# A change to a kernel

A Trainium2 kernel in Tile. Each change is traced through the code before it is run; then its result is given, and at the end why.

## The inputs

From the reference program:

~~~python
D_MODEL = 1024
BATCH = 1
SEQ = 256
DEPTH = 1
MEM_LEN = 256
CHUNK = 128
SG_GROUPS = 8
SG_GROUP_DIM = 64
SG_WIDTH = SG_GROUPS * SG_GROUP_DIM
MLA_HEADS = 8
MLA_NOPE = 64
MLA_ROPE = 32
MLA_V = 64
MLA_QK = MLA_NOPE + MLA_ROPE
MLA_Q_RANK = 384
MLA_KV_RANK = 256
MLA_WIDTH = MLA_HEADS * MLA_V
MEM_HEADS = 4
MEM_HEAD_DIM = 128
MEM_WIDTH = MEM_HEADS * MEM_HEAD_DIM
N_BRANCH = 3
D_FF = 2816
ROPE_BASE = 10000.0
EPS = 1e-6
Q_BLOCK = 128
NEG = -1e30
COL_U = 0
COL_V = COL_U + SG_WIDTH
COL_CQ = COL_V + SG_WIDTH
COL_CKV = COL_CQ + MLA_Q_RANK
COL_KR = COL_CKV + MLA_KV_RANK
COL_QM = COL_KR + MLA_ROPE
COL_GATE = COL_QM + MEM_WIDTH
IN_COLS = COL_GATE + N_BRANCH * D_MODEL
GRID_W = 64
CTX_LEN = 256
N_MIXERS = 2
CONV_WIDTH = 3
GLA_HEADS = 4
GLA_DK_TOT = D_MODEL // 2
GLA_DV_TOT = D_MODEL
GLA_DK = GLA_DK_TOT // GLA_HEADS
GLA_DV = GLA_DV_TOT // GLA_HEADS
GLA_GATE_RANK = 16
GLA_TAU = 16.0
GLA_CHUNK = 64
D_FF_2 = -(-8 * D_MODEL // (3 * 256)) * 256
N_ADA = 6
def setup_inputs(seed=0):
    out = dict(first_inputs(seed))
    for name, value in second_inputs(seed + 1).items():
        if name != "x":
            out[name + "_2"] = value
    return out
def setup_inputs(seed=0):
    import zlib
    import numpy as np
    out = dict(_drawn_inputs(seed))
    spreads = {}
    factors = {'b_gate': 8.0,
     'sg_ln_g': 28.644,
     'sg_ln_b': 64.0,
     'mla_cq_norm': 8.0,
     'mla_ckv_norm': 8.0,
     'mla_q_norm': 8.0,
     'mla_k_norm': 8.0,
     'mem_norm': 8.0,
     'mem_q_norm': 8.0,
     'mem_k_norm': 8.0,
     'ffn2_norm': 3.046,
     'ada_b_2': 3.959,
     'norm1_g_2': 5.463,
     'norm2_g_2': 64.0,
     'final_g_2': 7.825,
     'sg_b': 5.055}
    for name, (base, spread) in spreads.items():
        noise = np.random.default_rng([zlib.crc32(name.encode()), seed]).standard_normal(out[name].shape)
        drawn = base * np.exp(spread * noise) if base else spread * noise
        out[name] = __import__('jax').numpy.asarray(drawn.astype(out[name].dtype))
    for name, factor in factors.items():
        out[name] = (out[name] * factor).astype(out[name].dtype)
    return out
~~~

## The kernel

This version passes the check below. Parts that the changes do not touch are left out, as marked.

~~~python
from contextlib import ExitStack
import concourse.bass as bass
import concourse.tile as tile
from concourse import mybir
from concourse._compat import with_exitstack
from concourse.masks import make_identity
F32 = mybir.dt.float32
F32R = mybir.dt.float32r
I32 = mybir.dt.int32
AF = mybir.ActivationFunctionType
ALU = mybir.AluOpType
AX = mybir.AxisListType
PSUM = bass.MemoryType.PSUM
T = 256
D = 1024
KD = 8
FF = 2816
KF = 22
EPS = 1e-6
NEG = -1e30
H = 8
QK = 96
MH = 4
ROPE_INV = [
# ... lines 25 to 27 left out
TWO_PI_PARTS = (6.28125, 0.00193023681640625, 5.066394805908203e-06, 3.968374073792802e-09)
_ROUND = 12582912.0
WR = 5
WARM = (9, 8)
class Unit:
    def __init__(self, weights, pe, before=None, uses=()):
        self.weights, self.pe, self.before, self.uses = weights, pe, before, uses
        self.urgent = False
@with_exitstack
def block_kernel(ctx: ExitStack, tc: tile.TileContext, A: dict, out: bass.AP):
    nc = tc.nc
    act = nc.scalar.activation
    tt = nc.vector.tensor_tensor
    stt = nc.vector.scalar_tensor_tensor
# ... lines 42 to 44 left out
    ADD, SUB, MUL, MAX = ALU.add, ALU.subtract, ALU.mult, ALU.max
    ctx.enter_context(tc.manual_schedule())
    pers = ctx.enter_context(tc.tile_pool(name="pers", bufs=1))
    wp = ctx.enter_context(tc.tile_pool(name="wp", bufs=3))
    sm = ctx.enter_context(tc.tile_pool(name="sm", bufs=2))
    ps = ctx.enter_context(tc.tile_pool(name="ps", bufs=8, space=PSUM))
    def bank(shape):
        return ps.tile(shape, F32, tag="bank", name="bank")
    def small(n, tag, bufs=2):
        return sm.tile([128, n], F32, tag=tag, name=tag, bufs=bufs)
    M = (slice(0, 128), slice(128, 256))
    def wsrc(w, k0, k1, c0, c1):
        return w[128 * k0:128 * k1, c0:c1].rearrange("(k p) f -> p k f", p=128)
    class Weight:
        def __init__(self, src, a, b, gain=None):
            self.src, self.a, self.b, self.gain = src, a, b, gain
        def load(self):
            if self.src is None:
                return
            self.raw = wp.tile([128, self.a, self.b], F32, tag="raw", name="raw")
            nc.sync.dma_start(self.raw, self.src)
        def split(self):
# ... lines 67 to 69 left out
            self.hi = wp.tile([128, a, self.b], F32R, tag="whi", name="whi")
            self.lo = wp.tile([128, a, self.b], F32R, tag="wlo", name="wlo")
# ... lines 72 to 87 left out
    def mm3(o, sh, sl, mh, ml, start, stop):
        mm(o, sh, mh, start=start, stop=False)
        mm(o, sh, ml, start=False, stop=False)
        mm(o, sl, mh, start=False, stop=stop)
    def kouter(groups, mh, ml, n, ks=None):
        for k in (range(n) if ks is None else ks):
            for p, w, cs in groups:
                mm3(p, w.hi[:, k, cs], w.lo[:, k, cs], mh(k), ml(k), k == 0, k == n - 1)
    def tokmajor(p, sh, sl, w, t, k0, n, cs=slice(None)):
        s = slice(128 * t, 128 * t + 128)
        for k in range(k0, k0 + w.a):
            wh, wl = w.hi[:, k - k0, cs], w.lo[:, k - k0, cs]
            mm(p, sh(k)[:, s], wh, start=(k == 0), stop=False)
            mm(p, sh(k)[:, s], wl, start=False, stop=False)
            mm(p, sl(k)[:, s], wh, start=False, stop=(k == n - 1))
    sides = []
    state = {"split": 0, "load": 0, "real": 0}
    def side(g):
        sides.append(g)
        return g
    def wait(n):
        for _ in range(n):
            yield
    def step_sides():
        for g in list(sides):
            try:
                next(g)
            except StopIteration:
                sides.remove(g)
    def finish(g):
        for _ in g:
            pass
        if g in sides:
            sides.remove(g)
    def loads(n):
        while state["load"] < min(n, len(stream)):
            stream[state["load"]].load()
            state["load"] += 1
    def splits(limit):
        while state["split"] < len(stream):
            w = stream[state["split"]]
            real = isinstance(w, Weight)
            if real and state["real"] >= limit:
                return
            state["split"] += 1
            state["real"] += real
            yield from w.split()
            loads(state["split"] + 3)
    def plan(units):
        real = []
        for n, u in enumerate(units):
            stream.extend(u.weights)
            real.extend(w for w in u.weights if isinstance(w, Weight))
            for w in (*u.weights, *u.uses):
                w.until = n
            u.last = len(real)
        for n, u in enumerate(units):
            u.free = next((i for i, w in enumerate(real) if w.until > n), len(real))
    def run(units):
        for u in units:
            if u.before is not None:
                u.before()
            finish(splits(u.last))
            post = None
            gen = u.pe(*[w for w in u.weights if isinstance(w, Weight)])
            for r in gen:
                if r is not None:
                    post = r
                else:
                    step_sides()
            if u.urgent and post is not None:
                for _ in post:
                    pass
                post = None
            jobs = [j for j in (splits(u.free + 3), post) if j is not None]
            while jobs:
                for j in list(jobs):
# ... lines 165 to 169 left out
    ident = pers.tile([128, 128], F32, name="ident")
    make_identity(nc, ident)
    ones = pers.tile([128, 128], F32, name="ones")
    nc.vector.memset(ones, 1.0)
    warm = small(1, "warm", 1)
    act(warm, ones[:, 0:1], AF.Silu)
    def rsqrt(dst, ssum, n, scale):
        a, h, t = small(n, "rq_a"), small(n, "rq_h"), small(n, "rq_t")
        i = sm.tile([128, n], I32, tag="rq_i", name="rq_i")
        ts(a, ssum, scale, EPS, op0=MUL, op1=ADD)
        ts(i, a.bitcast(I32), 1, None, op0=ALU.arith_shift_right)
        ts(h, a, -0.5, None, op0=MUL)
        ts(dst.bitcast(I32), i, -1, 0x5F3759DF, op0=MUL, op1=ADD)
        for _ in range(3):
            tt(t, dst, dst, op=MUL)
            tt(t, t, h, op=MUL)
            stt(dst, t, 1.5, dst, op0=ADD, op1=MUL)
    xT = pers.tile([128, KD, T], F32, name="xT")
    NX = T + 2
    X = {}
    def xparts():
        X["h"] = pers.tile([128, KD, NX], F32R, tag="xhi", name="xhi")
        X["l"] = pers.tile([128, KD, NX], F32R, tag="xlo", name="xlo")
    def parts_of(h, l, n=T):
        return (lambda k: h[:, k, 0:n]), (lambda k: l[:, k, 0:n])
    def feed(rows):
        for k, g in rows:
            act(X["h"][:, k, 0:T], xT[:, k, :], AF.Copy, scale=g)
        yield
        for k, g in rows:
            stt(X["l"][:, k, 0:T], xT[:, k, :], g, X["h"][:, k, 0:T].bitcast(F32), op0=MUL, op1=SUB)
        for k, g in rows:
            if k == 0:
                X["sq"] = sm.tile([128, T], F32, tag="sqacc", name="sqacc")
                act(X["sq"], xT[:, k, :], AF.Square)
            else:
                sq = sm.tile([128, T], F32, tag="sq", name="sq")
# ... lines 207 to 209 left out
    def norm_col():
        pc = bank([128, 2])
        for t in range(2):
            mm(pc[:, t:t + 1], X["sq"][:, 128 * t:128 * t + 128], ones[:, 0:1], start=True, stop=True)
        rc = small(2, "rcol")
        rsqrt(rc, pc, 2, 1.0 / D)
        X["rc"] = rc
        X["rw"] = []
        for t in range(2):
            rw = sm.tile([128, 128], F32, tag="rw", name="rw")
            ts(rw, ones, rc[:, t:t + 1], None, op0=MUL)
            X["rw"].append(rw)
    def norm_row(half=False):
        pb = bank([128, T])
        for t in range(2):
            mm(pb[:, 128 * t:128 * t + 128], X["rw"][t], ident, start=True, stop=True)
        X["rb"] = sm.tile([128, T], F32, tag="rb", name="rb", bufs=1)
        act(X["rb"], pb, AF.Copy)
        if half:
            X["rh"] = sm.tile([128, T], F32, tag="rh", name="rh", bufs=1)
            act(X["rh"], pb, AF.Copy, scale=0.5)
    def bc2(ap, n=2):
        return ap.unsqueeze(1).to_broadcast([128, n, T])
    prow = pers.tile([128, 128], F32, name="prow")
    prow2 = pers.tile([40, 128], F32, name="prow2")
    pcol = pers.tile([128, 128], F32, name="pcol")
    pcol2 = pers.tile([128, 40], F32, name="pcol2")
    silc = pers.tile([128, 8], F32, name="silc")
    COL = {}
    at = 0
    VECS = (("mix_norm", 8), ("mem_norm", 8), ("ffn2_norm", 8), ("norm1_g_2", 8), ("norm2_g_2", 8),
# ... lines 241 to 245 left out
    NROW = at
    def load_params():
        for name, n in VECS:
            src = A[name]
            if name == "sg_b":
                src = src[0]
            elif name == "conv_w_2":
                src = src[0].rearrange("t (n p) -> (t n) p", p=128)
            else:
                src = src[0].rearrange("(n p) -> n p", p=128)
            nc.gpsimd.dma_start(prow[COL[name]:COL[name] + n, :], src)
        nc.gpsimd.dma_start(prow2, A["ada_b_2"][0, 0:5120].rearrange("(n p) -> n p", p=128))
    def params():
        pt = bank([128, NROW])
        nc.tensor.transpose(pt, prow[:NROW, :], ident[:NROW, :NROW])
        nc.vector.tensor_copy(pcol[:, 0:NROW], pt)
        pt = bank([128, 40])
        nc.tensor.transpose(pt, prow2, ident[:40, :40])
        nc.vector.tensor_copy(pcol2, pt)
        act(silc, pcol[:, COL["c_2"]:COL["c_2"] + 8], AF.Silu)
    def col(name, i=0):
        return pcol[:, COL[name] + i:COL[name] + i + 1]
    adac = pers.tile([128, 40], F32, name="adac")
    ACC = {}
    class Ada:
        def __init__(self, c, k2):
            self.c, self.k2 = c, k2
        def load(self):
            self.raw = wp.tile([128, 2, 1024], F32, tag="raw", name="araw")
            nc.sync.dma_start(self.raw, wsrc(A["ada_w_2"][0], 2 * self.k2, 2 * self.k2 + 2,
                                             1024 * self.c, 1024 * self.c + 1024))
        def split(self):
            for j in range(2):
                k = 2 * self.k2 + j
                if k == 0:
                    if "done" in ACC:
                        finish(ACC["done"])
                    ACC["a"] = sm.tile([128, 1024], F32, tag="adacc", name="adacc", bufs=1)
# ... lines 284 to 289 left out
        def done(self, acc):
            yield from wait(8)
            if self.c < 5:
                part = small(8, "adp")
# ... lines 294 to 306 left out
    g1p = pers.tile([128, 8], F32, name="g1p")
    g2p = pers.tile([128, 8], F32, name="g2p")
    stage = {}
    def open_pool(name, bufs):
        stage[name] = tc.tile_pool(name=name, bufs=bufs)
        return stage[name].__enter__()
    def close_pool(*names):
        for name in names:
            stage.pop(name).__exit__(None, None, None)
    H_ = {}
    def swiglu_post(pg, pu, i, n):
        rr = bc2(X["rb"], n)
        gr = H_["tmp"].tile([128, 2, T], F32, tag="gr", name="gr")[:, 0:n, :]
        tt(gr, pg, rr, op=MUL)
        act(gr, gr, AF.Silu)
        yield
        tt(gr, gr, pu, op=MUL)
        hh, hl = H_["hh"][:, i:i + n, :], H_["hl"][:, i:i + n, :]
        act(hh, gr, AF.Copy)
        yield
        tt(hl, gr, hh.bitcast(F32), op=SUB)
    def open_hid(n):
        def f():
            H_["tmp"] = open_pool("tmp" + n, 2)
            hid = H_["pool"] = open_pool("hid" + n, 1)
            H_["hh"] = hid.tile([128, KF, T], F32R, name="hh")
            H_["hl"] = hid.tile([128, KF, T], F32R, name="hl")
        return f
    def ffn_up_units(w, n, first=None):
        us = []
        banks = {}
        def wt(j):
            return [Weight(wsrc(w, 0, 8, c0 + 256 * j, c0 + 256 * j + 256), 8, 256) for c0 in (0, FF)]
        def pe0(*ws):
            b = [[bank([128, T]) for m in range(2)] for _ in ws]
            banks[0] = b
            kouter([(b[q][m], ws[q], M[m]) for q in range(2) for m in range(2)], *parts_of(X["h"], X["l"]), KD)
            yield
        def post0(pg, pu):
            norm_row(True)
            for m in range(2):
                yield from swiglu_post(banks[0][0][m].unsqueeze(1), banks[0][1][m].unsqueeze(1), m, 1)
            yield from swiglu_post(pg, pu, 2, 2)
        def pe(j, q):
            def f(wt_):
                p = bank([128, 2, T])
                banks[j, q] = p
                for m in range(2):
                    kouter([(p[:, m, :], wt_, M[m])], *parts_of(X["h"], X["l"]), KD)
                    if m == 0:
                        yield
                if j == 1 and q == 0:
                    norm_col()
                elif q == 1:
                    pg = banks.pop((j, 0))
                    yield post0(pg, p) if j == 1 else swiglu_post(pg, p, 2 * j, 2)
            return f
        us.append(first(banks) if first else Unit(wt(0), pe0, before=open_hid(n)))
# ... lines 365 to 368 left out
    def ffn_down_units(w, gain, before=None):
        us = []
        banks = {}
        def pe(mp, k0, k1):
            def f(wt_):
                if k0 == 0:
                    banks[mp] = [bank([128, T]) for _ in range(2)]
                hh, hl = H_["hh"], H_["hl"]
                for m in range(2):
                    for k in range(k0, k1):
                        mm3(banks[mp][m], wt_.hi[:, k - k0, M[m]], wt_.lo[:, k - k0, M[m]],
                            hh[:, k, :], hl[:, k, :], k == 0, k == KF - 1)
                    if m == 0:
                        yield
                if k1 == KF:
                    yield post(mp)
            return f
        def post(mp):
            for m in range(2):
                i = 2 * mp + m
                y = H_["tmp"].tile([128, T], F32, tag="y", name="y")
                tt(y, banks[mp][m], X["rh"], op=MUL)
                tt(xT[:, i, :], xT[:, i, :], y, op=ADD)
            yield from feed([(i, gain(i)) for i in (2 * mp, 2 * mp + 1)])
# ... lines 393 to 397 left out
    mkT = pers.tile([128, MH, T], F32, name="mkT")
    mv = pers.tile([128, 2, 512], F32, name="mv")
    MEM = {}
    class MemRows:
        def load(self):
            MEM["raw"] = wp.tile([128, 2, D], F32, tag="raw", name="m_tm")
            nc.sync.dma_start(MEM["raw"], A["mem"][0].rearrange("(t p) f -> p t f", p=128))
        def split(self):
            MEM["side"] = side(mem_prep())
            yield
    def mem_prep():
        for _ in range(4):
            yield
        mp = open_pool("memp", 1)
        raw = MEM["raw"]
        mh = mp.tile([128, KD, T], F32R, name="mh")
        ml = mp.tile([128, KD, T], F32R, name="ml")
        MEM["h"], MEM["l"] = mh, ml
        sh = small(4, "msh", 1)
        for q in range(4):
# ... lines 418 to 426 left out
            junk = H_["tmp"].tile([128, 512], F32, tag="gr", name="junk")
# ... lines 428 to 435 left out
    def mem_units():
        us = []
        w = A["mem_w_kv"][0]
        banks = {}
        def pe(c, k0):
            def f(wt_):
                if k0 == 0:
                    if c == 0:
                        finish(MEM["side"])
                    banks[c] = [bank([128, 512]) for _ in range(2)]
                for t in range(2):
                    tokmajor(banks[c][t], lambda k: MEM["h"][:, k, :], lambda k: MEM["l"][:, k, :], wt_, t, k0, KD)
                    if t == 0:
                        yield
                if k0 == 4:
                    yield post(c)
            return f
        def post(c):
            rm = MEM["r"]
            if c == 1:
                for t in range(2):
                    act(mv[:, t, :], banks[1][t], AF.Copy, scale=rm[:, t:t + 1])
                    yield
                close_pool("memp")
                return
            hs, hr = small(8, "hs"), small(8, "hr")
            for t in range(2):
                sq = H_["tmp"].tile([128, MH, 128], F32, tag="gr", name="sqk")
                act(sq.rearrange("p h d -> p (h d)"), banks[0][t], AF.Square, scale=rm[:, t:t + 1])
                nc.vector.tensor_reduce(hs[:, 4 * t:4 * t + 4], sq, axis=AX.X, op=ADD)
                yield
            rsqrt(hr, hs, 8, 1.0 / 128)
            kn = []
            for t in range(2):
                ts(hr[:, 4 * t:4 * t + 4], hr[:, 4 * t:4 * t + 4], rm[:, t:t + 1], None, op0=MUL)
                z = H_["tmp"].tile([128, MH, 128], F32, tag="gr", name="kn")
                tt(z, banks[0][t].rearrange("p (h d) -> p h d", d=128),
                   hr[:, 4 * t:4 * t + 4].unsqueeze(2).to_broadcast([128, MH, 128]), op=MUL)
                kn.append(z)
                yield
            side(kT_side(kn))
        def kT_side(kn):
            yield from wait(7)
            for t in range(2):
                px = bank([128, MH, 128])
                for h in range(MH):
                    nc.tensor.transpose(px[:, h, :], kn[t][:, h, :], ident)
                act(mkT[:, :, 128 * t:128 * t + 128], px, AF.Copy, scale=col("mem_k_norm"))
# ... lines 484 to 487 left out
    MC = {}
    def mix_consts():
        yield
        pos_i = pers.tile([128, 2], I32, name="pos_i")
        nc.gpsimd.dma_start(pos_i, A["positions"].rearrange("o (t p) -> p (o t)", p=128))
        inv = pers.tile([128, 16], F32, name="inv")
        for j in range(16):
            nc.gpsimd.memset(inv[:, j:j + 1], ROPE_INV[j])
        for n, key in (("mla_q_norm", "qg"), ("mla_k_norm", "kg")):
            MC[key] = pers.tile([128, QK], F32, name=key)
            nc.gpsimd.dma_start(MC[key], A[n][0:1, :].to_broadcast([128, QK]))
        mask = MC["mask"] = pers.tile([128, T], F32, name="mask")
# ... lines 500 to 516 left out
        sin = MC["sin"] = pers.tile([128, 2, 16], F32, name="sin")
        cos = MC["cos"] = pers.tile([128, 2, 16], F32, name="cos")
        act(sin, ang, AF.Sin)
        act(cos, ang, AF.Sin, scale=0.5)
        tt(cos, cos, cos, op=MUL)
        ts(cos, cos, -2.0, 1.0, op0=MUL, op1=ADD)
    def mix_units():
        us = []
        win = A["w_in"][0]
        B = {}
        G = {}
        def w3(shape, dt=F32, name="w3"):
            return B["mx"].tile(shape, dt, tag="w3", name=name, bufs=8)
        def w2(shape, name="w2"):
            return B["mx"].tile(shape, F32, tag="w2", name=name, bufs=6)
        def y4(shape, dt=F32R, name="y4"):
            return B["mx"].tile(shape, dt, tag="y4", name=name, bufs=4)
        def begin():
            B["mx"] = open_pool("mx", 1)
        def zunit(key, c0, c1, k0, post=None, before=None, mid=None, after=None):
            def f(wt_):
                if k0 == 0:
                    B[key] = [bank([128, c1 - c0]) for _ in range(2)]
                hi, lo = parts_of(X["h"], X["l"])
                for t in range(2):
                    tokmajor(B[key][t], hi, lo, wt_, t, k0, KD)
                    if t == 0:
                        yield
                        if mid:
                            mid()
                if after:
                    after()
                if post:
                    yield post()
            us.append(Unit([Weight(wsrc(win, k0, k0 + 4, c0, c1), 4, c1 - c0)], f, before=before))
        def lr_post():
# ... lines 553 to 555 left out
            kr = B["kr"] = B["mx"].tile([128, 2, 32], F32, name="kr")
# ... lines 557 to 574 left out
        def lr_T():
            yield from wait(4)
            z = B["lrz"]
            for q, (key, n) in enumerate((("cq", 3), ("ck", 2))):
# ... lines 579 to 588 left out
        def headchain(zs, g, key, after=()):
            hs, hr = small(16, "hs16"), small(16, "hr16")
            for t in range(2):
                sq = w3([128, H, QK], name="sq")
                ptt(sq, zs[t], zs[t], op=MUL)
                yield from wait(2)
                nc.vector.tensor_reduce(hs[:, 8 * t:8 * t + 8], sq, axis=AX.X, op=ADD)
            yield
            rsqrt(hr, hs, 16, 1.0 / QK)
            dst = B[key] = B["mx"].tile([QK, H, T], F32, name=key)
# ... lines 599 to 604 left out
            for t in range(2):
# ... lines 606 to 615 left out
                tt(x2, r[:, 2], r[:, 3], op=ADD)
                yield from wait(WR)
                for hp in range(2):
                    px = bank([QK, 4, 128])
# ... lines 620 to 623 left out
        def uq_pe(w0, w1):
            ws = (w0, w1)
            B["uq"] = {}
            for t in range(2):
                for c in range(2):
                    p = B["uq"][t, c] = bank([128, 4, QK])
                    tokmajor(p.rearrange("p h d -> p (h d)"), lambda k: B["cqh"][:, k, :], lambda k: B["cql"][:, k, :],
                             ws[c], t, 0, 3)
                yield
            yield uq_post()
        def uq_post():
            zs = []
            for t in range(2):
                z = w3([128, H, QK], name="qz")
                for c in range(2):
                    act(z[:, 4 * c:4 * c + 4, :], B["uq"][t, c], AF.Copy)
                zs.append(z)
                yield
            B["qside"] = side(headchain(zs, MC["qg"], "qT"))
        def ukv_pe(w):
            B["ukv"] = {}
            for t in range(2):
                for c in range(2):
                    p = B["ukv"][t, c] = bank([128, 4, 128])
                    tokmajor(p.rearrange("p h d -> p (h d)"), lambda k: B["ckh"][:, k, :], lambda k: B["ckl"][:, k, :],
                             w, t, 0, 2, slice(512 * c, 512 * c + 512))
                yield
            yield ukv_post()
        def ukv_post():
            zs = []
            vb = B["vb"] = B["mx"].tile([128, 2, H, 64], F32, name="vb")
# ... lines 655 to 681 left out
        def mq_T(zs):
            yield from wait(4)
            mqT = B["mqT"] = B["mx"].tile([128, MH, T], F32, name="mqT")
            for t in range(2):
                px = bank([128, MH, 128])
                for h in range(MH):
                    nc.tensor.transpose(px[:, h, :], zs[t][:, h, :], ident)
                act(mqT[:, :, 128 * t:128 * t + 128], px, AF.Copy, scale=col("mem_q_norm"))
                yield
        def to_parts(y, yh, yl, t):
            px = bank([128, 4, 128])
            for j in range(4):
                nc.tensor.transpose(px[:, j, :], y[:, 128 * j:128 * j + 128], ident)
            s = slice(128 * t, 128 * t + 128)
            act(yh[:, :, s], px, AF.Copy)
            tt(yl[:, :, s], px, yh[:, :, s].bitcast(F32), op=SUB)
        def v_post():
            uv = B["uv"] = B["mx"].tile([128, 4, 512], F32, tag="m8", name="uv")
            for t in range(2):
                act(uv[:, 2 + t, :], B["v"][t], AF.Gelu, scale=X["rc"][:, t:t + 1])
                yield
            B["sg"] = side(sg_side())
        def u_post():
            for t in range(2):
                act(B["uv"][:, t, :], B["u"][t], AF.Gelu, scale=X["rc"][:, t:t + 1])
                yield
            B["udone"] = True
        def sg_side():
# ... lines 710 to 733 left out
            for t in range(2):
# ... lines 735 to 737 left out
                ptt(vt, vt, lnw[1], op=ADD)
            yield from wait(4)
            for q in range(2):
                px = bank([128, 4, 128])
# ... lines 742 to 758 left out
            for t in range(2):
                ptt(mts[t], mts[t], uv[:, t, :], op=MUL)
            yield from wait(3)
            for t in range(2):
                to_parts(mts[t], yh, yl, t)
                yield
        def gate_unit(b, mp, sig=()):
            def f(wt_):
                p = bank([128, 2, T])
                for m in range(2):
                    kouter([(p[:, m, :], wt_, M[m])], *parts_of(X["h"], X["l"]), KD)
                    if m == 0:
                        yield
                yield post(p)
            def post(p):
                g = G[b, mp] = w3([128, 2, T], name="gate")
                tt(g, p, bc2(X["rb"]), op=MUL)
                yield
                for bb in sig:
                    yield from sigmoids(bb)
            c0 = 2208 + 1024 * b + 256 * mp
            us.append(Unit([Weight(wsrc(win, 0, 8, c0, c0 + 256), 8, 256)], f))
        def sigmoids(b):
            for mp in range(4):
                for m in range(2):
                    act(G[b, mp][:, m, :], G[b, mp][:, m, :], AF.Sigmoid, bias=col("b_gate", 8 * b + 2 * mp + m))
                yield
        def branch_units(b, wname, ykey, need, post2=None, before=None):
            def pe(hf):
                def f(wt_):
                    yh, yl = B[ykey]
                    if hf == 0 and b == 0:
                        B["merged"] = B["mx"].tile([128, KD, T], F32, tag="m8", name="merged")
                    pp = []
                    for q in range(2):
                        p = bank([128, 2, T])
                        for m in range(2):
                            cs = slice(256 * q + 128 * m, 256 * q + 128 * m + 128)
                            kouter([(p[:, m, :], wt_, cs)], lambda k: yh[:, k, :], lambda k: yl[:, k, :], 4)
                        pp.append(p)
                        if q == 0:
                            yield
                    yield post(hf, pp)
                return f
            def post(hf, pp):
                for q in range(2):
                    mp = 2 * hf + q
                    md = B["merged"][:, 2 * mp:2 * mp + 2, :]
                    g = G.pop((b, mp))
                    if b == 0:
                        tt(md, pp[q], g, op=MUL)
                    else:
                        tt(g, pp[q], g, op=MUL)
                        (tt if post2 else ptt)(md, md, g, op=ADD)
                    yield
                    if post2:
                        post2(mp)
# ... lines 816 to 831 left out
        def softmax2(e):
            ef = e.rearrange("p h k -> p (h k)")
            px = bank([128, 4, 128])
            for j in range(4):
                nc.tensor.transpose(px[:, j, :], ef[:, 128 * j:128 * j + 128], ident)
            eT = w2([128, 4, 128], "eT")
            act(eT, px, AF.Copy)
            return eT
        def attention(lag=2):
# ... lines 841 to 846 left out
            E, ET, S, O = {}, {}, {}, {}
# ... lines 848 to 896 left out
        def start_attention():
            finish(B["mqside"])
            B["att"] = side(attention())
# ... lines 900 to 922 left out
        def pre_c():
            finish(B["att"])
# ... lines 925 to 927 left out
        def before_c():
            old()
            for b in (2, 1):
                for _ in sigmoids(b):
                    pass
        us[nb].before = before_c
        def merged_parts(mp):
            ks = slice(2 * mp, 2 * mp + 2)
            md = B["merged"][:, ks, :]
            h, l = w3([128, 2, T], F32R, "mh"), w3([128, 2, T], F32R, "ml")
            act(h, md, AF.Copy)
            tt(l, md, h.bitcast(F32), op=SUB)
            O_[mp] = (h, l)
        O_ = {}
        branch_units(1, "w_branch_b", "yb", (), merged_parts)
        def wo_pe(mps):
            def f(*ws):
                if mps[0] == 0:
                    xparts()
                b = [bank([128, T]) for _ in range(2 * len(mps))]
                hl = [(lambda k, i=i: O_[k // 2][i][:, k % 2, :]) for i in range(2)]
                gs = [(p, ws[m // 2], M[m % 2]) for m, p in enumerate(b)]
                if len(ws) > 1:
                    kouter(gs, *hl, KD)
                else:
                    for g in gs:
                        kouter([g], *hl, KD)
                        yield
                yield wo_post(mps[0], b)
            return f
        def wo_post(mp, b):
            for m in range(len(b)):
                i = 2 * mp + m
                tt(xT[:, i, :], xT[:, i, :], b[m], op=ADD)
                if m % 2:
                    yield from feed([(j, col("ffn2_norm", j)) for j in (i - 1, i)])
# ... lines 964 to 967 left out
    def shift_cols(s0):
        xh, xl = X["h"], X["l"]
        for p in (xh, xl):
            nc.vector.memset(p[:, :, T:NX].bitcast(F32), 0.0)
        sh = adac[:, s0:s0 + 8].unsqueeze(2)
        nc.vector.tensor_copy(xh[:, :, T:T + 1], sh)
        tt(xl[:, :, T:T + 1], sh, xh[:, :, T:T + 1].bitcast(F32), op=SUB)
    def conv_units():
        us = []
        B = {}
        w = A["conv_w_in_2"][0]
        cw = COL["conv_w_2"]
        loc = {}
        def banks_of(mp):
            for i in (2 * mp, 2 * mp + 1):
                loc[i] = [bank([128, NX]) for _ in range(3)]
        def tile_unit(mp, q, ms, w, row=False):
            def f(*_):
                if q == 0:
                    banks_of(mp)
                for m in ms:
                    kouter([(loc[2 * mp + m][q], w, M[m])], *parts_of(X["h"], X["l"], NX), KD)
                    if m != ms[-1]:
                        yield
                if row:
                    yield post0()
                elif q == 1:
                    yield conv_part(mp)
                elif q == 2 and mp > 0:
                    yield gate_part(2 * mp + ms[-1])
            return f
        def first(*ws):
            banks_of(0)
            kouter([(loc[m][q], ws[q], M[m]) for q in range(2) for m in range(2)], *parts_of(X["h"], X["l"], NX), KD)
            norm_col()
            yield
        def begin():
            B["tmp"] = open_pool("cvt", 2)
            cv = open_pool("cv", 1)
            B["yh"] = cv.tile([128, KD, T], F32R, name="cyh")
            B["yl"] = cv.tile([128, KD, T], F32R, name="cyl")
        C = {}
        def conv_part(mp):
            tmp, rb = B["tmp"], X["rb"]
            st = []
            for i in (2 * mp, 2 * mp + 1):
                p = loc[i]
                bb = tmp.tile([128, 2], F32, tag="bb", name="bb")
                for q in range(2):
                    act(bb[:, q:q + 1], p[q][:, T:T + 1], AF.Copy)
                t1 = tmp.tile([128, T], F32, tag="t1", name="t1")
                t2 = tmp.tile([128, T], F32, tag="t2", name="t2")
# ... lines 1020 to 1024 left out
            for i, bb, t1, t2 in st:
                cvv = C[i] = tmp.tile([128, 4, 64], F32, tag="cvv", name="cvv", bufs=3)
# ... lines 1027 to 1035 left out
        def gate_part(i):
            p = loc.pop(i)
            bb = B["tmp"].tile([128, 1], F32, tag="bg", name="bg")
            t3 = B["tmp"].tile([128, T], F32, tag="t3", name="t3")
            act(bb, p[2][:, T:T + 1], AF.Copy)
            tt(t3, p[2][:, 0:T], X["rb"], op=MUL)
            yield
            stt(t3, t3, bb, C.pop(i).rearrange("p r c -> p (r c)"), op0=ADD, op1=MUL)
            act(B["yh"][:, i, :], t3, AF.Copy)
            yield
            tt(B["yl"][:, i, :], t3, B["yh"][:, i, :].bitcast(F32), op=SUB)
        def post0():
            norm_row()
            yield from conv_part(0)
            yield from gate_part(0)
            yield from gate_part(1)
        for mp in range(4):
            ws = [Weight(wsrc(w, 0, 8, c0 + 256 * mp, c0 + 256 * mp + 256), 8, 256) for c0 in (1024, 2048, 0)]
            if mp == 0:
                us.append(Unit(ws[:2], first, before=begin))
            else:
                us.extend(Unit([ws[q]], tile_unit(mp, q, (0, 1), ws[q])) for q in range(2))
            us.append(Unit([ws[2]], tile_unit(mp, 2, (0,), ws[2])))
            us.append(Unit([], tile_unit(mp, 2, (1,), ws[2], mp == 0), uses=[ws[2]]))
        us[-1].urgent = us[-2].urgent = True
        def out_first(*ws):
            xparts()
            shift_cols(24)
            b = [bank([128, T]) for _ in range(4)]
            kouter([(b[m], ws[m // 2], M[m % 2]) for m in range(4)], *parts_of(B["yh"], B["yl"]), KD)
            yield out_post(b, 0)
        def out_pe(mp):
            def f(wt_):
                b = [bank([128, T]) for _ in range(2)]
                for m in range(2):
                    kouter([(b[m], wt_, M[m])], *parts_of(B["yh"], B["yl"]), KD)
                    if m == 0:
                        yield
                yield out_post(b, 2 * mp)
            return f
        def out_post(b, i0):
            for m, p in enumerate(b):
                i = i0 + m
                stt(xT[:, i, :], p, adac[:, 16 + i:17 + i], xT[:, i, :], op0=MUL, op1=ADD)
                if m % 2:
                    yield from feed([(j, g2p[:, j:j + 1]) for j in (i - 1, i)])
        wo = [Weight(wsrc(A["conv_w_out_2"][0], 0, 8, 256 * mp, 256 * mp + 256), 8, 256) for mp in range(4)]
        us.append(Unit(wo[:2], out_first))
        for mp in (2, 3):
            us.append(Unit([wo[mp]], out_pe(mp)))
        return us
    F3 = {}
    def last_units():
        us = []
        w = A["ffn_w_in_2"][0]
        loc = {}
        def begin():
            F3["tmp"] = open_pool("tmp3", 2)
            hid = open_pool("hid3", 1)
            for n, sh, dt in (("hh", [128, KF, T], F32R), ("hl", [128, KF, T], F32R), ("x4", [128, 2, D], F32),
                              ("fgb", [128, D], F32), ("g2b", [128, D], F32), ("part", [128, 2], F32),
                              ("root", [128, 2], F32)):
                F3[n] = hid.tile(sh, dt, name="f3" + n)
            ACC["g2b"] = F3["g2b"]
            nc.gpsimd.dma_start(F3["fgb"], A["final_g_2"].unsqueeze(0).to_broadcast([128, D]))
            nc.gpsimd.dma_start(F3["g2b"], A["ada_b_2"][0:1, 5120:6144].to_broadcast([128, D]))
        def post(i):
            pg, pu = loc.pop(i)
            tmp, rb = F3["tmp"], X["rb"]
            bb = tmp.tile([128, 2], F32, tag="bb", name="bb")
            act(bb[:, 0:1], pg[:, T:T + 1], AF.Copy)
            act(bb[:, 1:2], pu[:, T:T + 1], AF.Copy)
            gr = tmp.tile([128, T], F32, tag="gr", name="gr")
            ur = tmp.tile([128, T], F32, tag="ur", name="ur")
            tt(gr, pg[:, 0:T], rb, op=MUL)
            act(gr, gr, AF.Silu, bias=bb[:, 0:1])
            tt(ur, pu[:, 0:T], rb, op=MUL)
            yield
            stt(gr, ur, bb[:, 1:2], gr, op0=ADD, op1=MUL)
            hh, hl = F3["hh"][:, i, :], F3["hl"][:, i, :]
            act(hh, gr, AF.Copy)
            yield
            tt(hl, gr, hh.bitcast(F32), op=SUB)
        def first(*ws):
            b = [[bank([128, NX]) for _ in range(2)] for m in range(2)]
            loc[0], loc[1] = b
            kouter([(b[m][q], ws[q], M[m]) for m in range(2) for q in range(2)], *parts_of(X["h"], X["l"], NX), KD)
            norm_col()
            yield
        def tile_unit(i, q, wq):
            def f(*_):
                if q == 0:
                    loc[i] = [bank([128, NX]) for _ in range(2)]
                kouter([(loc[i][q], wq, M[i % 2])], *parts_of(X["h"], X["l"], NX), KD)
                if i == 2 and q == 1:
                    yield post0()
                elif q == 1:
                    yield post(i)
            return f
        def post0():
            norm_row()
            yield from post(0)
            yield from post(1)
            yield from post(2)
        for j in range(KF // 2):
            ws = [Weight(wsrc(w, 0, 8, c0 + 256 * j, c0 + 256 * j + 256), 8, 256) for c0 in (0, FF)]
            if j == 0:
                us.append(Unit(ws, first, before=begin))
                continue
            for m in range(2):
                for q in range(2):
                    us.append(Unit([ws[q]] if m == 0 else [], tile_unit(2 * j + m, q, ws[q]), uses=[ws[q]]))
        def x4_side():
            for q in range(4):
                yield
                t, hf = q // 2, q % 2
                px = bank([128, 4, 128])
                for n in range(4):
                    nc.tensor.transpose(px[:, n, :], xT[:, 4 * hf + n, 128 * t:128 * t + 128], ident)
                act(F3["x4"][:, t, 512 * hf:512 * hf + 512], px.rearrange("p a b -> p (a b)"), AF.Copy)
                yield
        us[12].before = lambda: side(x4_side())
        wd = A["ffn_w_out_2"][0]
        pd = {}
        CH = ((0, 512), (512, 768), (768, 1024))
        ss = small(6, "fss", 1).rearrange("p (t c) -> p t c", c=3)
        def down(ci, k0, k1):
            def f(wt_):
                c0, c1 = CH[ci]
                if k0 == 0:
                    pd[ci] = [bank([128, c1 - c0]) for _ in range(2)]
                for t in range(2):
                    tokmajor(pd[ci][t], lambda k: F3["hh"][:, k, :], lambda k: F3["hl"][:, k, :], wt_, t, k0, KF)
                    if t == 0:
                        yield
                if k1 == KF:
                    yield dpost(ci)
            return f
        def down_last(t, ws):
            def f(*_):
                c0, c1 = CH[-1]
                if ws[0][0] == 0:
                    pd[t, 2] = bank([128, c1 - c0])
                for k0, w in ws:
                    tokmajor(pd[t, 2], lambda k: F3["hh"][:, k, :], lambda k: F3["hl"][:, k, :], w, t, k0, KF)
                    yield
                if ws[-1][0] + ws[-1][1].a == KF:
                    yield finale(t)
            return f
        def dpost_t(p, t, ci):
            c0, c1 = CH[ci]
            xs = F3["x4"][:, t, c0:c1]
            y = F3["tmp"].tile([128, 512], F32, tag="yf", name="yf")[:, 0:c1 - c0]
            tt(y, p, F3["g2b"][:, c0:c1], op=MUL)
            tt(xs, xs, y, op=ADD)
            act(y, xs, AF.Square, accum_out=ss[:, t, ci:ci + 1])
            tt(xs, xs, F3["fgb"][:, c0:c1], op=MUL)
        def dpost(ci):
            for t in range(2):
                dpost_t(pd[ci][t], t, ci)
                yield
            if ci == 1:
                tt(F3["part"], ss[:, :, 0], ss[:, :, 1], op=ADD)
                ts(F3["part"], F3["part"], 1.0 / D, EPS, op0=MUL, op1=ADD)
                act(F3["root"], F3["part"], AF.Sqrt)
        def finale(t):
            part, root = F3["part"][:, t:t + 1], F3["root"][:, t:t + 1]
            dpost_t(pd[t, 2], t, 2)
            s = ss[:, t, 2:3]
            act(root, s, AF.Sqrt, scale=1.0 / D, bias=part)
            v, y = small(1, "fv"), small(1, "fy")
            ts(v, s, 1.0 / D, part, op0=MUL, op1=ADD)
            nc.vector.reciprocal(y, root)
            stt(v, y, v, y, op0=MUL, op1=MUL)
            ts(v, v, -0.5, 1.5, op0=MUL, op1=ADD)
            tt(y, y, v, op=MUL)
            for c0, c1, q in ((0, 320, nc.scalar), (320, 672, nc.sync), (672, 1024, nc.sync)):
                xs = F3["x4"][:, t, c0:c1]
                if q is nc.scalar:
                    act(xs, xs, AF.Copy, scale=y)
                else:
                    ts(xs, xs, y, None, op0=MUL)
                q.dma_start(out[0, 128 * t:128 * t + 128, c0:c1], xs)
# ... lines 1219 to 1229 left out
    frow = pers.tile([8, 128], F32, name="frow")
    fcol = pers.tile([128, 8], F32, name="fcol")
    def first_unit(banks):
        w = A["ffn1_w_gu"][0]
        ws = [Weight(None, 8, 256) for _ in range(2)]
        def before():
            open_hid("1")()
            xin = open_pool("xin", 1)
            x_tm = xin.tile([128, 2, D], F32, name="x_tm")
            xparts()
            for wt_ in ws:
                wt_.raw = wp.tile([128, 8, 256], F32, tag="raw", name="raw")
                wt_.hi = wp.tile([128, 8, 256], F32R, tag="whi", name="whi")
                wt_.lo = wp.tile([128, 8, 256], F32R, tag="wlo", name="wlo")
# ... lines 1244 to 1254 left out
            wu = xin.tile([128, T], F32R, name="wu")
            nc.vector.memset(wu.bitcast(F32), 0.0)
            pw = bank([128, T])
            def keep_warm(n):
                for _ in range(n):
                    mm(pw, wu[:, 0:128], wu, start=True, stop=True)
# ... lines 1261 to 1265 left out
            def tr(q):
                for j in range(2):
                    k = 2 * q + j
                    px[k] = bank([128, T])
                    for t in range(2):
                        nc.tensor.transpose(px[k][:, 128 * t:128 * t + 128], x_tm[:, t, 128 * k:128 * k + 128], ident)
# ... lines 1272 to 1275 left out
            def part(q, i):
                ks = slice(2 * q, 2 * q + 2)
                act(ws[i].hi[:, ks, :], ws[i].raw[:, ks, :], AF.Copy)
                tt(ws[i].lo[:, ks, :], ws[i].raw[:, ks, :], ws[i].hi[:, ks, :].bitcast(F32), op=SUB)
            def xpart(q):
                for j in range(2):
                    k = 2 * q + j
                    xh = X["h"][:, k, 0:T]
                    act(xh, px[k], AF.Copy, scale=fcol[:, k:k + 1])
                    stt(X["l"][:, k, 0:T], px[k], fcol[:, k:k + 1], xh.bitcast(F32), op0=MUL, op1=SUB)
            def squares(q):
                for k in (2 * q, 2 * q + 1):
                    act(xT[:, k, :], px[k], AF.Copy)
                    if k == 0:
                        sq = X["sq"] = sm.tile([128, T], F32, tag="sqacc", name="sqacc")
                    else:
                        sq = sm.tile([128, T], F32, tag="sq", name="sq")
                    ptt(sq, xT[:, k, :], xT[:, k, :], op=MUL)
                    if k > 0:
                        ptt(X["sq"], X["sq"], sq, op=ADD)
            for q in range(4):
# ... lines 1297 to 1300 left out
                for i in range(2):
                    if i == 1:
                        part(q, 1)
                        squares(q)
                    kouter([(b[i][m], ws[i], M[m]) for m in range(2)], *parts_of(X["h"], X["l"]), KD,
                           (2 * q, 2 * q + 1))
            close_pool("xin")
            load_params()
        def pe(*_):
            yield
        return Unit(ws, pe, before=before)
    up1 = ffn_up_units(A["ffn1_w_gu"][0], "1", first_unit)
    mem = mem_units()
    dn1 = ffn_down_units(A["ffn1_w_down"][0], lambda i: col("mix_norm", i), before=xparts)
    mix = mix_units()
    up2 = ffn_up_units(A["ffn2_w_gu"][0], "2")
    dn2 = ffn_down_units(A["ffn2_w_down"][0], lambda i: g1p[:, i:i + 1])
    cnv = conv_units()
    fin = last_units()
    up1[5].before = lambda: (params(), side(mix_consts()))
    up1[-6].weights.append(MemRows())
    slots = [up1[n] for n in (9, 11, 13, 15, 20)] + [mem[1], mem[3], dn1[1]] + dn1[5::2]
    slots += up2[2:9:2] + up2[13:20:2]
    for n, u in enumerate(slots):
        u.weights.append(Ada(n // 4, n % 4))
    for k2 in range(4):
        fin[4 * k2 + 8].weights.append(Ada(5, k2))
    def dn2_begin():
        xparts()
        stt(g1p, adac[:, 8:16], 1.0, pcol[:, COL["norm1_g_2"]:COL["norm1_g_2"] + 8], op0=ADD, op1=MUL)
        shift_cols(0)
    dn2[0].before = dn2_begin
    mix_begin = mix[0].before
    mix[0].before = lambda: (close_pool("hid1", "tmp1"), mix_begin())
    up2_begin = up2[0].before
    def to_up2():
        close_pool("mx")
        up2_begin()
    up2[0].before = to_up2
    cnv_begin = cnv[0].before
    cnv[0].before = lambda: (close_pool("hid2", "tmp2"), cnv_begin())
    cout = cnv[-3].pe
    def g2p_first(*ws):
        stt(g2p, adac[:, 32:40], 1.0, pcol[:, COL["norm2_g_2"]:COL["norm2_g_2"] + 8], op0=ADD, op1=MUL)
        yield from cout(*ws)
    cnv[-3].pe = g2p_first
    fin_begin = fin[0].before
    fin[0].before = lambda: (close_pool("cv", "cvt"), fin_begin())
    units = up1 + mem + dn1 + mix + up2 + dn2 + cnv + fin
    for stage_units in (up1, dn1, mix, up2, dn2, cnv):
        stage_units[-1].urgent = True
# ... lines 1352 to 1354 left out
_INS = [
# ... lines 1356 to 1362 left out
def kernel(**inputs):
    import numpy as _np
    import concourse.bacc as _bacc
    import concourse.tile as _tile
    from concourse import mybir as _mybir
    from concourse.bass_utils import run_bass_kernel_spmd as _run
    nc = _bacc.Bacc("TRN2", target_bir_lowering=False, num_devices=1)
    arrays, aps = {}, {}
    for name in _INS:
        a = _np.ascontiguousarray(inputs[name])
        arrays["in_" + name] = a
        aps[name] = nc.dram_tensor("in_" + name, a.shape, _mybir.dt.from_np(a.dtype), kind="ExternalInput").ap()
    out = nc.dram_tensor("out_0", (1, T, D), F32, kind="ExternalOutput").ap()
# ... lines 1376 to 1380 left out
~~~

## The check

Each version is built for the chip and then run in the instruction-level simulator with its race detector on. The run must end, and the outputs must be finite and agree with the reference within bounds. A version can fail by a data race, a semaphore race, a deadlock, NaN or inf, wrong values, a read of memory that it has not written, or a refusal by the build. The simulator fills memory that was never written with NaN and refuses most reads of bytes that still belong to an earlier tile. Tile gives a tile its slot at its first write; tiles of one tag take their slots in the order in which the code first writes them, while other ready work may be reordered; a deadlock over slots is found when the kernel is built. The race detector takes semaphore waits and drains, with what follows from them, as order. Queue order serves between TensorE's matmuls and transposes, except in the row-tile case below; on another engine it does not order a compute instruction's write after an earlier compute instruction's read, whatever the distance. It also counts as data races, when nothing orders them, two engines on one PSUM bank and 32-partition quadrant, reads included; two matmuls from different row tiles of one tiling mode into one bank and quadrant; and two Pool instructions in which different Q7 cores both read or both write the same 16 partitions, the cores being counted from each operand's start partition. A wait on an engine's compute instruction covers its earlier compute instructions. Most reads of SBUF or PSUM bytes last written under another tensor's name are refused, padding included.

## Change 1, to the kernel above

~~~diff
--- before.py
+++ after.py
@@ -1099,52 +1099,65 @@
             ACC["g2b"] = F3["g2b"]
             nc.gpsimd.dma_start(F3["fgb"], A["final_g_2"].unsqueeze(0).to_broadcast([128, D]))
             nc.gpsimd.dma_start(F3["g2b"], A["ada_b_2"][0:1, 5120:6144].to_broadcast([128, D]))
-        def post(i):
-            pg, pu = loc.pop(i)
-            tmp, rb = F3["tmp"], X["rb"]
-            bb = tmp.tile([128, 2], F32, tag="bb", name="bb")
-            act(bb[:, 0:1], pg[:, T:T + 1], AF.Copy)
-            act(bb[:, 1:2], pu[:, T:T + 1], AF.Copy)
-            gr = tmp.tile([128, T], F32, tag="gr", name="gr")
-            ur = tmp.tile([128, T], F32, tag="ur", name="ur")
-            tt(gr, pg[:, 0:T], rb, op=MUL)
-            act(gr, gr, AF.Silu, bias=bb[:, 0:1])
-            tt(ur, pu[:, 0:T], rb, op=MUL)
-            yield
-            stt(gr, ur, bb[:, 1:2], gr, op0=ADD, op1=MUL)
-            hh, hl = F3["hh"][:, i, :], F3["hl"][:, i, :]
-            act(hh, gr, AF.Copy)
-            yield
-            tt(hl, gr, hh.bitcast(F32), op=SUB)
+        G3 = {}
+        def gate_part(j):
+            for i in (2 * j, 2 * j + 1):
+                pg = loc[i][0]
+                bb = F3["tmp"].tile([128, 1], F32, tag="bb", name="bb")
+                act(bb, pg[:, T:T + 1], AF.Copy)
+                gr = G3[i] = F3["tmp"].tile([128, T], F32, tag="gr", name="gr", bufs=4)
+                tt(gr, pg[:, 0:T], X["rb"], op=MUL)
+                act(gr, gr, AF.Silu, bias=bb)
+            yield
+        def up_part(j):
+            st = []
+            for i in (2 * j, 2 * j + 1):
+                pu = loc.pop(i)[1]
+                bb = F3["tmp"].tile([128, 1], F32, tag="bu", name="bu")
+                act(bb, pu[:, T:T + 1], AF.Copy)
+                ur = F3["tmp"].tile([128, T], F32, tag="ur", name="ur")
+                tt(ur, pu[:, 0:T], X["rb"], op=MUL)
+                st.append((i, bb, ur, G3.pop(i)))
+            yield
+            for i, bb, ur, gr in st:
+                stt(gr, ur, bb, gr, op0=ADD, op1=MUL)
+                act(F3["hh"][:, i, :], gr, AF.Copy)
+            yield
+            for i, bb, ur, gr in st:
+                tt(F3["hl"][:, i, :], gr, F3["hh"][:, i, :].bitcast(F32), op=SUB)
         def first(*ws):
             b = [[bank([128, NX]) for _ in range(2)] for m in range(2)]
             loc[0], loc[1] = b
             kouter([(b[m][q], ws[q], M[m]) for m in range(2) for q in range(2)], *parts_of(X["h"], X["l"], NX), KD)
             norm_col()
             yield
-        def tile_unit(i, q, wq):
-            def f(*_):
-                if q == 0:
-                    loc[i] = [bank([128, NX]) for _ in range(2)]
-                kouter([(loc[i][q], wq, M[i % 2])], *parts_of(X["h"], X["l"], NX), KD)
-                if i == 2 and q == 1:
+        def tile_unit(j, q):
+            def f(wt_):
+                for m in range(2):
+                    if q == 0:
+                        loc[2 * j + m] = [None, None]
+                    p = loc[2 * j + m][q] = bank([128, NX])
+                    kouter([(p, wt_, M[m])], *parts_of(X["h"], X["l"], NX), KD)
+                    if m == 0:
+                        yield
+                if j == 1 and q == 1:
                     yield post0()
                 elif q == 1:
-                    yield post(i)
+                    yield up_part(j)
+                elif j > 1:
+                    yield gate_part(j)
             return f
         def post0():
             norm_row()
-            yield from post(0)
-            yield from post(1)
-            yield from post(2)
+            for j in range(2):
+                yield from gate_part(j)
+                yield from up_part(j)
         for j in range(KF // 2):
             ws = [Weight(wsrc(w, 0, 8, c0 + 256 * j, c0 + 256 * j + 256), 8, 256) for c0 in (0, FF)]
             if j == 0:
                 us.append(Unit(ws, first, before=begin))
-                continue
-            for m in range(2):
-                for q in range(2):
-                    us.append(Unit([ws[q]] if m == 0 else [], tile_unit(2 * j + m, q, ws[q]), uses=[ws[q]]))
+            else:
+                us.extend(Unit([ws[q]], tile_unit(j, q)) for q in range(2))
         def x4_side():
             for q in range(4):
                 yield
@@ -1154,7 +1167,7 @@
                     nc.tensor.transpose(px[:, n, :], xT[:, 4 * hf + n, 128 * t:128 * t + 128], ident)
                 act(F3["x4"][:, t, 512 * hf:512 * hf + 512], px.rearrange("p a b -> p (a b)"), AF.Copy)
                 yield
-        us[12].before = lambda: side(x4_side())
+        us[6].before = lambda: side(x4_side())
         wd = A["ffn_w_out_2"][0]
         pd = {}
         CH = ((0, 512), (512, 768), (768, 1024))
@@ -1324,7 +1337,7 @@
     for n, u in enumerate(slots):
         u.weights.append(Ada(n // 4, n % 4))
     for k2 in range(4):
-        fin[4 * k2 + 8].weights.append(Ada(5, k2))
+        fin[3 * k2 + 4].weights.append(Ada(5, k2))
     def dn2_begin():
         xparts()
         stt(g1p, adac[:, 8:16], 1.0, pcol[:, COL["norm1_g_2"]:COL["norm1_g_2"] + 8], op0=ADD, op1=MUL)
~~~

### Trace

1. The hunks, in order.
- Hunk 1a: `post(i)` is split into `gate_part(j)` and `up_part(j)`. Tags of these parts in `tmp3`: "bb" now [128,1], new "bu" [128,1], "gr" now with `bufs=4`, "ur" with 2 slots as before.
- Hunk 1b: `tile_unit(j, q)` now handles one weight and two banks (m = 0, 1) per unit, and yields between them. The banks are created per (m, q).
- Hunk 1c: `post0` moves from the unit (i=2, q=1) to the unit (j=1, q=1), and now covers tiles 0 to 3. The up units drop from 41 to 21.
- Hunk 2: `x4_side` starts at `us[6]` instead of `us[12]`.
- Hunk 3: `Ada(5, k2)` attaches to `fin[4]`, `fin[7]`, `fin[10]`, `fin[13]`.

2. The PSUM pool is `ps` with `bufs=8`, and every bank comes from the one tag "bank". A [128, NX] fp32 tile is 258 × 4 = 1032 bytes, padded to one 2 KiB bank. A tile takes its slot at its first write and frees it after its last reader.

3. Banks on entry to `fin`. `cnv[-1]` is marked urgent, so `run` drains its `out_post` before the next unit. The posts of earlier units that are not marked urgent are drained in the `while jobs` loop, whose body is left out. The readers of the conv banks are therefore traced ahead of `first`, and none depends on later code. All 8 slots can come free.

4. Passing version, by hand, as a check on the count.
- `first`: `b` is 4 banks (tiles 0 and 1, gate and up). Held: 4.
- `norm_col()`: `pc = bank([128, 2])`, held 5. Its reader is `ts(a, ssum, ...)` in `rsqrt`, which needs only `pc`, so the count returns to 4.
- Unit (i=2, q=0) writes `loc[2][0]`: 5. Unit (i=2, q=1) writes `loc[2][1]`: 6.
- `post0` calls `norm_row()`: `pb = bank([128, T])` is the 7th of 8. It fits and agrees with `bufs=8`.

5. Changed version, same count.
- `fin[0]`, `first`: 4 banks `loc[0][0]`, `loc[0][1]`, `loc[1][0]`, `loc[1][1]`. It ends with a bare `yield`, so there is no post and nothing reads them. `pc` comes and goes. Held: 4.
- `fin[1]` is `tile_unit(1, 0)`: m=0 writes `loc[2][0]`, m=1 writes `loc[3][0]`. Held: 6. The tail tests are `j == 1 and q == 1` false, `q == 1` false, `j > 1` false. No post is yielded.
- `fin[2]` is `tile_unit(1, 1)`: m=0 writes `loc[2][1]`, taking the slot `pc` freed or the last unused one, and m=1 writes `loc[3][1]`. Held: 8. It then yields `post0()`.
- `post0` begins with `norm_row()`: `pb = bank([128, T])`, first written by `mm(pb[:, 128 * t:128 * t + 128], X["rw"][t], ident, start=True, stop=True)`. This is a ninth live tile under a tag with 8 slots.

6. Can one of the eight banks free before `pb` is written? The readers of each are these.
- Gate banks: `act(bb, pg[:, T:T + 1], AF.Copy)` and `tt(gr, pg[:, 0:T], X["rb"], op=MUL)`.
- Up banks: `act(bb, pu[:, T:T + 1], AF.Copy)` and `tt(ur, pu[:, 0:T], X["rb"], op=MUL)`.

All of these are traced inside `post0`, after `norm_row()` has rebound `X["rb"] = sm.tile(..., tag="rb", bufs=1)` and traced `act(X["rb"], pb, AF.Copy)`. Each of the eight banks has a `tt` reader that needs the new `rb`.

7. The chain closes on itself:
- The matmul into `pb` needs a "bank" slot.
- A slot frees only after a `tt(..., X["rb"], op=MUL)` on one of the eight banks.
- That `tt` needs `act(X["rb"], pb, AF.Copy)`.
- That activation needs the matmul into `pb`.

8. Could reordering write `pb` earlier, while only 6 or 7 slots are taken? Its data input `X["rw"]` is ready soon after `norm_col`. However, tiles of one tag are first written in the order in which the code writes them. The `kouter` calls for `loc[2][1]` and `loc[3][1]` run in the body of `f`, before `yield post0()`. `post0` is a generator, so its body is traced only when `run` steps it as a job after `gen` is exhausted. The eight first writes precede that of `pb` on every schedule.

9. Does a tile need less than a whole bank, so that two could share? PSUM tiles are padded to one bank and a tag has `bufs` slots. The Trainium skill, "PSUM — Partial Sum Buffer", gives 8 banks of 2 KiB per partition. No ninth slot exists. The cycle is a deadlock over slots, which is found when the kernel is built.

10. Could something fail earlier? SBUF in `tmp3`: "gr" grows from 2 × 1024 to 4 × 1024 bytes per partition. "bu" adds two padded slots of a few bytes each, and "bb" shrinks in shape. The growth is about 2 KiB. The full total cannot be formed because several allocations are in lines left out. `hid3` holds 2 × 22528 + 8192 + 2 × 4096 bytes, and that is unchanged. A space refusal is possible, but the printed lines do not show one.

11. Trace-time errors in Python.
- `loc[2 * j + m] = [None, None]` is set at q=0; its entry 0 is filled at q=0 and its entry 1 at q=1.
- `gate_part` reads `loc[i][0]` and `up_part` does `loc.pop(i)[1]` and `G3.pop(i)`. In `post0` each `gate_part(j)` precedes its `up_part(j)`.
- For j ≥ 2, `gate_part(j)` is the post of q=0 and is drained before the q=1 unit runs.
- `f(wt_)` takes one argument. At `fin[4]`, `fin[7]`, `fin[10]` and `fin[13]` the added `Ada` is filtered out by `isinstance(w, Weight)`.

No exception appears in these lines.

12. The remaining places, briefly.
- Middle trip j=5: 2 gate banks, 2 up banks and at most one `px` from `x4_side` are live, beside banks of j=4 that are still draining. Their readers need only the existing `rb`, so no cycle forms there.
- "gr" holds at most 2 + 2 tiles against 4 slots. "bb", "bu" and "ur" each hold 2 against 2.
- Last trip j=10 writes `hh` and `hl` rows 20 and 21 of KF = 22, in range.
- `act(..., bias=bb)` and `stt(gr, ur, bb, gr, ...)` take a [128,1] fp32 SBUF scalar written just before under the same name. Each `tt` has at most one PSUM input.
- `Ada(5, 3)` at `fin[13]` leaves at least seven units before `dpost` reads `g2b`. The body of `done` is left out.

13. Weighing. The slot cycle of steps 5 to 9 follows from printed lines and holds on every schedule. It arises at build time, so it comes before any race or value check in the simulator. The only rival is an SBUF refusal from the 2 KiB of growth, which is possible but not shown. The forecast is a deadlock over the "bank" slots at `pb` in `norm_row()`, called from `post0` of `last_units`.

Verdict before the run: it deadlocks (chance of passing: 3 in 100).

### Result

The version deadlocked.

~~~text
DeadlockException: Deadlock detected!
Tile bank_8798 (needed by I-8799, InstMatmult from kernel.py::225) is waiting for a slot of tag 'bank' (without tag= or offset=, a tile's tag is its name) of pool 'ps' (bufs=8); all of that tag's slots are held by bank_8541, bank_8542, bank_8543, bank_8544, bank_8682, bank_8707, bank_8745, bank_8770.
Tile araw_8824 (needed by I-8825, InstDMACopy from kernel.py::275) is waiting for a slot of tag 'raw' of pool 'wp' (bufs=3); all of that tag's slots are held by raw_8680, raw_8738, raw_8743.
If the tiles on a line above must be live at the same time, raise bufs= for their tag or give some of them another tag.
  line 1389, in kernel: with _tile.TileContext(nc) as tc:
~~~

## Trying a fix

Steps 5 to 8 found it: bank_8798 at line 225 is the `pb` of `norm_row()`, needed while all 8 'bank' slots hold `loc` tiles. The 'raw' line likely follows from that stall. `norm_row()` and the gate halves must come before the second half of `j == 1`.

~~~diff
--- before.py
+++ after.py
@@ -1141,6 +1141,6 @@
                     if m == 0:
                         yield
-                if j == 1 and q == 1:
-                    yield post0()
+                if j == 1:
+                    yield post0(q)
                 elif q == 1:
                     yield up_part(j)
@@ -1148,9 +1148,9 @@
                     yield gate_part(j)
             return f
-        def post0():
-            norm_row()
+        def post0(q):
+            if q == 0:
+                norm_row()
             for j in range(2):
-                yield from gate_part(j)
-                yield from up_part(j)
+                yield from (up_part if q else gate_part)(j)
         for j in range(KF // 2):
             ws = [Weight(wsrc(w, 0, 8, c0 + 256 * j, c0 + 256 * j + 256), 8, 256) for c0 in (0, FF)]
~~~

After `tile_unit(1, 0)` six banks are held and `pb` is the seventh. The gate parts release four, so two up banks remain and `tile_unit(1, 1)` brings the count to four. The four "gr" tiles kept in `G3` fill exactly the four slots until `up_part(0)` releases two. An SBUF refusal over the larger `tmp3` or trouble in the left-out `Ada` lines remains possible, but seems unlikely. Chance of passing: 87 in 100.

The patched version passed the check.

The run confirms that the slot cycle is gone and that the larger `tmp3` fits; the patched version was not run on a chip. The patch cures the fault. "`norm_row()` and the gate halves must come before" is too strong: only `norm_row()` must come earlier, and it need only precede the first write of `loc[3][1]`. With `loc[2][1]` written, seven banks are held and `pb` fits as the eighth; once `act(X["rb"], pb, AF.Copy)` has read it, `loc[3][1]` can take its slot. Its cost is that both up banks of tiles 0 and 1 stay held through `tile_unit(1, 1)`. Reading tile 0 and 1 whole after `tile_unit(1, 0)` would free them.

## Why change 1 failed

The rule is that a tile whose result every holder's reader needs must be written while a slot of its tag is still free. It comes from `bufs=8` and from the check's statement that tiles of one tag are first written in code order. In the original kernel `post0` ran with 6 banks held, so `pb` was the 7th.

On a chip. The build stops while the instructions are being ordered, so no program exists and nothing reaches a chip.

The trace in hindsight. Step 5 decided it by counting the live banks before `pb`; steps 6 to 8 closed the cycle. The run settles step 10's doubt: the build reported the deadlock, not a space refusal, and the patched version keeps "gr" with `bufs=4`. Step 3 and the draining claim in step 11 rested on the left-out body of the `while jobs` loop, and so did the patch's count, which takes `post0(0)` to be drained before `tile_unit(1, 1)`. Step 10's sum for `hid3` leaves out the two small tiles `part` and `root`, which the change does not touch. The `Ada` spacing in step 12 rested on the left-out `done`. The trace did not foresee the secondary wait on tag "raw", which went away with the cycle in the patched version.

To carry over. When a change regroups matmul units or defers their evacuation, count the live tiles of the PSUM tag at each new first write against `bufs`. Check above all a bank, such as the norm broadcast, whose result every held bank's reader needs.
